# A change to a kernel

A Trainium2 kernel in Tile. Each change is traced through the code before it is run; then its result is given, and at the end why.

## The inputs

From the reference program:

~~~python
D_MODEL = 1024
BATCH = 1
SEQ = 512
DEPTH = 2
ATT_HEADS = 8
ATT_KV_HEADS = 2
HEAD_DIM = 64
IDX_HEADS = 8
IDX_DIM = 64
TOPK_MAX = 256
Q_BLOCK = 128
ROPE_THETA = 10000.0
RWKV_HEADS = 4
RWKV_HEAD = 64
RWKV_DECAY_LORA = 32
RWKV_A_LORA = 32
RWKV_MV_LORA = 32
RWKV_GATE_LORA = 64
RWKV_GN_EPS = 64e-5
GDN_HEADS = 4
GDN_HEAD = 64
GDN_CONV = 4
GDN_CHUNK = 64
D_FF = 2816
NORM_EPS = 1e-6
ATT_W = ATT_HEADS * HEAD_DIM
KV_W = ATT_KV_HEADS * HEAD_DIM
RWKV_W = RWKV_HEADS * RWKV_HEAD
GDN_W = GDN_HEADS * GDN_HEAD
MIX_W = ATT_W + RWKV_W + GDN_W
ATT_SPLITS = (ATT_W, KV_W, KV_W, IDX_HEADS * IDX_DIM, IDX_DIM, IDX_HEADS)
RWKV_SPLITS = (RWKV_W, RWKV_W, RWKV_W, RWKV_DECAY_LORA, RWKV_A_LORA, RWKV_GATE_LORA)
GDN_SPLITS = (GDN_W, GDN_W, GDN_W, GDN_W, GDN_HEADS, GDN_HEADS)
RWKV_IN = sum(RWKV_SPLITS)
GROUP_SPLITS = (sum(ATT_SPLITS), RWKV_IN, sum(GDN_SPLITS))
IN_W = sum(GROUP_SPLITS)
GRID_W = 64
CTX_LEN = 256
N_EVEN = (DEPTH + 1) // 2
N_ODD = DEPTH // 2
def setup_inputs(seed=0):
    out = dict(first_inputs(seed))
    for name, value in second_inputs(seed + 1).items():
        if name != "x":
            out[name + "_2"] = value
    return out
def setup_inputs(seed=0):
    import zlib
    import numpy as np
    out = dict(_drawn_inputs(seed))
    spreads = {}
    factors = {'att_q_norm': 8.0,
     'att_k_norm': 8.0,
     'rwkv_a0': 3.08,
     'rwkv_gn_w': 5.625,
     'rwkv_gn_b': 5.206,
     'rwkv_v0': 8.0,
     'rwkv_v_down': 7.233,
     'rwkv_v_up': 7.099,
     'gdn_o_norm': 4.679,
     'ctx_2': 6.401,
     'ada_b_2': 2.751,
     'norm1_g_2': 2.783,
     'norm2_g_2': 4.311,
     'q_norm_g_2': 8.0,
     'kv_norm_g_2': 8.0,
     'q_gain_2': 8.0,
     'k_gain_2': 8.0}
    for name, (base, spread) in spreads.items():
        noise = np.random.default_rng([zlib.crc32(name.encode()), seed]).standard_normal(out[name].shape)
        drawn = base * np.exp(spread * noise) if base else spread * noise
        out[name] = __import__('jax').numpy.asarray(drawn.astype(out[name].dtype))
    for name, factor in factors.items():
        out[name] = (out[name] * factor).astype(out[name].dtype)
    return out
~~~

## The kernel

This version passes the check below. Parts that the changes do not touch are left out, as marked.

~~~python
from contextlib import ExitStack, contextmanager
import math
import numpy as np
import concourse.bass as bass
import concourse.tile as tile
from concourse import mybir
from concourse._compat import with_exitstack
F32 = mybir.dt.float32
F32R = mybir.dt.float32r
I32 = mybir.dt.int32
BF16 = mybir.dt.bfloat16
AF = mybir.ActivationFunctionType
ALU = mybir.AluOpType
AX = mybir.AxisListType
D = 1024
T = 512
F = 2816
KD = D // 128
NF = F // 128
SL = 1024
EPS = 1e-6
# ... lines 22 to 28 stand in the diff
    same = (i[:, None] // 64) == (i[None, :] // 64)
    le = (i[:, None] <= i[None, :])
# ... lines 31 to 33 left out
    pos = np.arange(T, dtype=f)
# ... lines 35 to 62 left out
_PO = {}
# ... lines 64 to 78 left out
class Net:
    def __init__(self, ctx, tc, cst):
        self.ctx, self.tc, self.nc = ctx, tc, tc.nc
        nc = self.nc
        self.xp = ctx.enter_context(tc.tile_pool(name="xp", bufs=1))
        self.sm = ctx.enter_context(tc.tile_pool(name="sm", bufs=2))
        self.fp = ctx.enter_context(tc.tile_pool(name="fp", bufs=1))
        self.wraw = ctx.enter_context(tc.tile_pool(name="wraw", bufs=3))
        self.whi = ctx.enter_context(tc.tile_pool(name="whi", bufs=2))
        self.wlo = ctx.enter_context(tc.tile_pool(name="wlo", bufs=2))
        self.ps = ctx.enter_context(tc.tile_pool(name="ps", bufs=1, space=bass.MemoryType.PSUM))
        self.dr = ctx.enter_context(tc.tile_pool(name="dr", bufs=1, space=bass.MemoryType.DRAM))
        self.cst = self.xp.tile([128, _CN], F32, name="cst")
        self.reset = self.xp.tile([128, T], BF16, name="reset")
# ... lines 93 to 98 stand in the diff
    def phase(self):
        self.base += 400000
        self.next = {}
        self.tc.cur_priority = self.base
    @contextmanager
    def stream(self, tag, level):
        old, pri = self.tag, self.tc.cur_priority
        key = (tag, level)
        self.tag, self.tc.cur_priority = tag, self.next.get(key, self.base + int(level * 40000))
        yield
        self.next[key] = self.tc.cur_priority
        self.tag, self.tc.cur_priority = old, pri
    def c(self, name):
        o, n = _CO[name]
# ... lines 113 to 121 stand in the diff
    def slab(self, src, k, n):
        nc = self.nc
        raw = self.wraw.tile([128, SL], F32, tag="wraw", name="wraw")
        hi = self.whi.tile([128, SL], F32R, tag="whi", name="whi")
        lo = self.wlo.tile([128, SL], F32R, tag="wlo", name="wlo")
        nc.sync.dma_start(out=raw[:, :k * n].rearrange("p (k n) -> p k n", k=k), in_=src)
        nc.scalar.copy(out=hi[:, :k * n], in_=raw[:, :k * n])
# ... lines 129 to 136 left out
    def split(self, src, hi, lo):
        self.nc.scalar.copy(out=hi, in_=src)
        self.nc.vector.tensor_sub(out=lo, in0=src, in1=hi.bitcast(F32))
# ... lines 140 to 145 left out
        for _ in range(3):
# ... lines 147 to 150 left out
    def split_x(self, x, g):
        nc = self.nc
        hi, lo = [], []
# ... lines 154 to 171 left out
            nc.tensor.matmul(b[:, t * 128:(t + 1) * 128], lhsT=bc(rc[:, t:t + 1], [128, 128]), rhs=self.c("ident"),
                             start=(t == 0), stop=(t == nt - 1))
# ... lines 174 to 176 left out
    def sumsq(self, xs, w=T):
# ... lines 178 to 186 left out
    def split_mod(self, x, G, sh, w=T, tag="xs"):
        nc = self.nc
        _, r = self.rms(self.sumsq(x, w), "od", w // 128, EPS)
        per = T // w
        hi, lo = [], []
# ... lines 192 to 202 left out
    def ffn(self, x, xs, wg, wu, wd, scale):
        nc = self.nc
        xh, xl, r = xs
        hh, hl = [], []
        for f0 in range(0, NF, 2):
            tags = ("pj", "pj", "c", "c") if f0 % 4 == 0 else ("a", "a", "x", "x")
            pb = [[self.bank("pg", tags[2 * i + j]) for j in range(2)] for i in range(2)]
# ... lines 210 to 216 left out
            for i in range(2):
                t1, t2 = self.f("t1"), self.f("t2")
                if r is not None:
                    nc.vector.tensor_mul(out=t1, in0=pb[i][0], in1=r)
                    nc.scalar.activation(out=t1, in_=t1, func=AF.Silu)
                    nc.vector.tensor_mul(out=t2, in0=pb[i][1], in1=r)
                    nc.vector.tensor_mul(out=t2, in0=t1, in1=t2)
                else:
# ... lines 225 to 232 stand in the diff
        nc = self.nc
        nk = len(order)
        for half in range(2):
            pb = [self.bank(f"pd{d}", t) for d, t in enumerate(("a", "a", "x", "x") if (half == 0) == (first == "a") else ("pj", "pj", "c", "c"))]
# ... lines 237 to 248 left out
class Mix:
    def __init__(self, net, l, x, par, w_in, lup, v_down, v_up, w_out, vfirst, fill=lambda: None):
# ... lines 251 to 253 left out
        self.sm = net.sm
        (self.xh, self.xl, self.r), self.rc = net.split_x(x, self.p("mix_norm"))
        xd = n.dr.tile([128, KD, T], F32, name=f"xd{l}")
        for k in range(KD):
            nc.sync.dma_start(out=xd[:, k], in_=x[k])
        self.lp = net.xp.tile([128, 256], F32, tag="lp", name="lp")
        nc.scalar.dma_start(out=self.lp, in_=lup)
        if l:
            self.v_down, self.v_up = v_down, v_up
# ... lines 263 to 268 stand in the diff
            self.kr.append(self.rwkv_kr(0))
        with chain("x", 1):
            self.index_in()
        with chain("a"):
            self.kr.append(self.rwkv_kr(1))
# ... lines 274 to 304 stand in the diff
            for i in (4, 5, 6, 7):
                self.yh[i], self.yl[i] = n.f("yh", F32R), n.f("yl", F32R)
                n.split(self.y[i], self.yh[i], self.yl[i])
        x[:] = [n.f("x", tag="x") for _ in range(KD)]
        with n.stream("w", 5):
            for k in range(KD):
# ... lines 311 to 315 left out
    def proj_fm(self, c0, n=128):
        with self.n.stream("w", 2):
# ... lines 318 to 321 left out
            P = self.n.f("pz")
            self.nc.vector.tensor_mul(out=P[:n], in0=b[:n], in1=self.r[:n])
        return P
    def proj_tm(self, c0, evac, tiles=range(4)):
        with self.n.stream("w", 2):
            bs = [self.n.bank("pt") for _ in range(2)]
            for kh in range(2):
                wh, wl = self.n.slab(self.w_in[kh * 512:(kh + 1) * 512, c0:c0 + 256].rearrange("(k p) n -> p k n", p=128), 4, 256)
                for j, t in enumerate(tiles):
                    o = bs[j // 2][:, (j % 2) * 256:(j % 2 + 1) * 256]
                    for k in range(4):
                        kk = kh * 4 + k
                        ts = slice(t * 128, (t + 1) * 128)
# ... lines 335 to 343 left out
        self.nc.tensor.transpose(out, in_, self.n.c("ident")[:in_.shape[0], :in_.shape[0]])
# ... lines 345 to 351 left out
        nc.scalar.copy(out=self.xt, in_=b[:, :320].rearrange("p (t c) -> p t c", t=4))
    def rope_tables(self, g):
# ... lines 354 to 360 left out
        for h in range(2):
            o, s = slice(h * 32, h * 32 + 32), slice(32 - h * 32, 64 - h * 32)
            nc.gpsimd.tensor_mul(out=b[:, :, o], in0=sd[:, :, o], in1=bc(g3[:, :, s], [128, 4, 32]))
        return a, b
    def rope(self, x, a, b, nh, out):
        nc = self.nc
        x3 = x.rearrange("p (h c) -> p h c", h=nh)
        u3 = self.n.f("rpu")[:, :nh * 64].rearrange("p (h c) -> p h c", h=nh)
        w = lambda m: bc(m.rearrange("p (o c) -> p o c", o=1), [128, nh, m.shape[1]])
        for h in range(2):
            o, s = slice(h * 32, h * 32 + 32), slice(32 - h * 32, 64 - h * 32)
            nc.vector.tensor_mul(out=u3[:, :, o], in0=x3[:, :, s], in1=w(b[:, o]))
        nc.gpsimd.tensor_mul(out=out, in0=x3, in1=w(a))
        nc.vector.tensor_add(out=out, in0=out, in1=u3)
    def stack_q(self, x):
# ... lines 376 to 380 left out
        for e in range(2):
            q = self.n.f("qs", F32R)
            src = b[e * 64:(e + 1) * 64]
# ... lines 384 to 387 left out
    def proj_q(self, c0, tiles=range(4)):
# ... lines 389 to 393 left out
    def index_in(self):
        nc, n = self.nc, self.n
        sm = self.sm
# ... lines 397 to 437 left out
    def att_in(self):
        nc, n, sm = self.nc, self.n, self.sm
        kk, sq = n.f("kk"), n.f("ksq")
        self.v = n.f("v").rearrange("p (t c) -> p t c", t=4)
        def evac(t, b):
            nc.scalar.activation(out=kk[:, t * 128:(t + 1) * 128], in_=b[:, 0:128], func=AF.Copy, scale=self.rc[:, t:t + 1])
            nc.scalar.activation(out=self.v[:, t], in_=b[:, 128:256], func=AF.Copy, scale=self.rc[:, t:t + 1])
        self.proj_tm(592, evac)
        yield
        nc.scalar.activation(out=sq, in_=kk, func=AF.Square, scale=0.125)
        kss = n.s([128, 8], "kss", 1)
        nc.vector.tensor_reduce(out=kss, in_=sq.rearrange("p (h c) -> p h c", c=64), axis=AX.X, op=ALU.add)
        krs = n.rsqrt(kss, 8, EPS)
        ka, kb = self.rope_tables(self.p("k_norm"))
        b = [n.bank("kT") for _ in range(2)]
        for t in range(4):
            kr = n.f("kr")[:, :256].rearrange("p (g a c) -> p g a c", g=2, a=2)
            self.rope(kk[:, t * 128:(t + 1) * 128], ka[:, t], kb[:, t], 2, kr[:, :, 0, :])
            s = bc(krs[:, 2 * t:2 * t + 2].rearrange("p (g o) -> p g o", o=1), [128, 2, 64])
            nc.vector.tensor_mul(out=kr[:, :, 1, :], in0=kr[:, :, 0, :], in1=s)
            nc.gpsimd.tensor_copy(out=kr[:, :, 0, :], in_=kr[:, :, 1, :])
            for g in range(2):
                self.tr(b[g][:, t * 128:(t + 1) * 128], kr[:, g].rearrange("p a c -> p (a c)"))
        self.kh = [n.f(f"kh{g}", F32R) for g in range(2)]
        self.kl = [n.f(f"kl{g}", F32R) for g in range(2)]
        for g in range(2):
            n.split(b[g], self.kh[g], self.kl[g])
        self.qab = self.rope_tables(self.p("q_norm"))
        self.q = self.proj_q(848)
        qss = n.s([128, 32], "qss", 1)
        for t in range(4):
            sq = n.f("qsq")
            nc.scalar.activation(out=sq, in_=self.q[t], func=AF.Square, scale=0.125)
            nc.vector.tensor_reduce(out=qss[:, t * 8:(t + 1) * 8], in_=sq.rearrange("p (h c) -> p h c", c=64), axis=AX.X, op=ALU.add)
# ... lines 472 to 493 stand in the diff
                                               op0=ALU.add, op1=ALU.max, accum_out=mx[:, h:h + 1])
                c = slice(t * 8 + h, t * 8 + h + 1)
                hs = slice(h, h + 1)
                nc.vector.scalar_tensor_tensor(out=nb[:, hs], in0=mx[:, hs], scalar=-1.0, in1=qsc[:, c], op0=ALU.mult, op1=ALU.mult)
# ... lines 498 to 518 stand in the diff
        nc, n, sm = self.nc, self.n, self.sm
        n.uid += 1
        s1 = n.dr.tile([64, 2064], F32, name=f"s1_{n.uid}")
        s2 = n.dr.tile([2, 64, 256], F32, name=f"s2_{n.uid}")
# ... lines 523 to 526 left out
        for th in range(2):
# ... lines 528 to 538 left out
                                 in1=bc(X[:, s:s + 1, 0:m], [64, a, m]))
            nc.vector.tensor_add(out=X[:, s + 1:, 0:m], in0=X[:, s + 1:, 0:m], in1=tt)
        nc.vector.tensor_copy(out=x16[:, 1].rearrange("p (c r) -> p c r", c=16), in_=X.rearrange("p r c -> p c r"))
        q.dma_start(out=s2.rearrange("a p c -> p a c"), in_=x16)
        xs2 = n.f("xs16")
        X0, XT0 = self.half("X0"), self.half("XT0")
        m16 = n.c("m16").rearrange("p (o g c) -> p o g c", o=1, g=8)
        for a, t in enumerate((X0, XT0)):
            xs = xs2[:, a * 128:(a + 1) * 128].rearrange("p (i c) -> p i c", i=8)
            q.dma_start(out=xs, in_=s2[a].rearrange("(i g) (r c) -> g r i c", i=8, r=16))
            for th in range(2):
                nc.vector.tensor_mul(out=t[th].rearrange("p i (g c) -> p i g c", g=8),
                                     in0=bc(xs[:, th * 4:th * 4 + 4].rearrange("p i (o c) -> p i o c", o=1), [128, 4, 8, 16]),
                                     in1=bc(m16, [128, 4, 8, 16]))
        w2 = lambda m, k=2: bc(m.rearrange("p (o c) -> p o c", o=1), [128, k, m.shape[1]])
        for th in range(2):
            for e in range(2):
                L = G[th][e][:, :, 0:128]
                nc.vector.tensor_mul(out=L, in0=L, in1=w2(n.c("off16")))
# ... lines 558 to 564 left out
        ST = self.half("ST")
        prod(X0, lambda th, i: G[th][i % 2][:, i // 2, 0:128], lambda h, b: nc.scalar.copy(out=ST[h], in_=b))
        v = R
        for _ in range(3):
            w = self.half("v")
            prod(ST, v, lambda h, b: nc.vector.tensor_add(out=w[h], in0=b, in1=R[h]))
            v = w
        WU = self.half("WU")
        if beta is None:
            prod(XT0, v, lambda h, b: nc.scalar.copy(out=WU[h], in_=b))
        else:
            prod(XT0, v, lambda h, b: nc.vector.tensor_mul(
# ... lines 577 to 579 left out
        es = lambda e: slice(e * 64, e * 64 + 64)
        tok = lambda th, u: slice(th * 256 + u * 128, th * 256 + u * 128 + 128)
        bR = n.bank("bR")
        for th, u, e in blocks:
# ... lines 584 to 589 left out
        for th in range(2):
            nc.gpsimd.memset(M[th], 0.0)
            nc.gpsimd.memset(B[th], 0.0)
        for cp in range(2):
# ... lines 594 to 605 left out
            for th in range(2):
                for e in range(2):
                    v = lambda a: a[es(e), cp::2, es(e)]
                    src = lambda a: b[es(e), a * 256 + th * 128:a * 256 + (th + 1) * 128].rearrange("p (u k) -> p u k", u=2)
# ... lines 610 to 613 left out
        for th, u, e in blocks:
# ... lines 615 to 633 left out
        self.nc.scalar.copy(out=w.rearrange("p (i c) -> p i c", i=8), in_=bc(y.rearrange("p (i o) -> p i o", o=1), [128, 8, 64]))
# ... lines 635 to 643 left out
    def shifted(self, c0, j, out):
        nc = self.nc
        P = self.proj_fm(c0)
        nc.scalar.activation(out=out, in_=P, func=AF.Copy, scale=self.omu[:, j:j + 1])
        nc.vector.scalar_tensor_tensor(out=out[:, 1:T], in0=P[:, 0:T - 1], scalar=self.p("mu", j), in1=out[:, 1:T],
                                       op0=ALU.mult, op1=ALU.add)
        return out
    def rwkv_in(self):
        nc, n = self.nc, self.n
        c0 = self.c0r = 1360
        self.omu, self.oka = n.s([128, 7], "omu", 1), n.s([128, 2], "oka", 1)
        nc.vector.tensor_scalar(out=self.omu, in0=self.p("mu"), scalar1=-1.0, scalar2=1.0, op0=ALU.mult, op1=ALU.add)
        nc.vector.tensor_scalar(out=self.oka, in0=self.p("k_a"), scalar1=-1.0, scalar2=1.0, op0=ALU.mult, op1=ALU.add)
        lo = self.lo = n.f("lo")
        self.shifted(c0 + 768, 6, lo)
        nc.scalar.activation(out=lo[0:32], in_=lo[0:32], func=AF.Tanh)
        nc.scalar.activation(out=lo[64:128], in_=lo[64:128], func=AF.Sigmoid)
        self.vs = [self.shifted(c0 + 512 + hp * 128, 4 + hp, n.f(f"v{hp}", tag="ca"[hp])) for hp in range(2)]
# ... lines 662 to 687 left out
    def rwkv(self, hp):
        nc, n, c0, v = self.nc, self.n, self.c0r, self.vs[hp]
        k, r = self.kr[hp]
        z = []
        for j in (slice(0, 32), slice(32, 64), slice(64, 128)):
            b = n.bank("z")
            nc.tensor.matmul(b, lhsT=self.lp[j, hp * 128:(hp + 1) * 128], rhs=self.lo[j], start=True, stop=True)
            z.append(b)
        sg, a, g = n.f("sg"), n.f("a"), n.f("g")
        nc.scalar.activation(out=sg, in_=z[0], func=AF.Sigmoid, bias=self.p("w0", hp))
        nc.scalar.activation(out=a, in_=z[1], func=AF.Sigmoid, bias=self.p("a0", hp))
        nc.scalar.copy(out=g, in_=z[2])
        cs = n.f("cs")
        nc.vector.tensor_tensor_scan(out=cs, data0=n.reset, data1=sg, initial=0.0, op0=ALU.mult, op1=ALU.add)
        nc.vector.tensor_sub(out=sg, in0=cs, in1=sg)
        sq = n.f("sq")
        nc.scalar.activation(out=sq, in_=k, func=AF.Square, scale=self.p("k_k", hp))
# ... lines 705 to 707 left out
        nc.vector.scalar_tensor_tensor(out=kkn, in0=k, scalar=self.p("k_k", hp), in1=b, op0=ALU.mult, op1=ALU.mult)
# ... lines 709 to 721 left out
        AR = [n.f("AR").rearrange("p (u a c) -> p u a c", u=2, a=2) for _ in range(2)]
        hv = lambda x, th: x[:, th * 256:(th + 1) * 256].rearrange("p (u c) -> p u c", u=2)
        for th in range(2):
            nc.vector.scalar_tensor_tensor(out=AR[th][:, :, 0, :], in0=hv(kkn, th), scalar=-1.0, in1=hv(e1, th), op0=ALU.mult, op1=ALU.mult)
            nc.vector.tensor_mul(out=AR[th][:, :, 1, :], in0=hv(r, th), in1=hv(e3, th))
        be, ka = n.f("be"), n.f("ka")
# ... lines 728 to 736 left out
        R = self.half("R")
# ... lines 738 to 740 left out
        b8 = b.rearrange("p (i c) -> p i c", i=8)
        for th in range(2):
            nc.scalar.copy(out=R[th][:, :, 0:64], in_=b8[:, th * 4:th * 4 + 4])
        BH, KH, V = [n.f(nm).rearrange("p (i c) -> p i c", i=8) for nm in ("BH", "KH", "V")]
        nc.scalar.copy(out=BH, in_=self.to_tm(bh))
        nc.scalar.copy(out=KH, in_=self.to_tm(kh))
        nc.scalar.copy(out=V, in_=self.to_tm(v))
        mask = n.cst[:, _CO["strict"][0]:_CO["strict"][0] + 256]
        m2 = bc(mask.rearrange("p (o c) -> p o c", o=1), [128, 2, 256])
        GB, GK = [[[n.f(nm).rearrange("p (u c) -> p u c", u=2) for e in range(2)] for th in range(2)] for nm in ("GB", "GK")]
        for src, dst in ((be, GB), (ka, GK)):
            for th in range(2):
                for e in range(2):
                    es = slice(e * 64, e * 64 + 64)
                    b = n.bank("G")
                    for u in range(2):
                        t = th * 2 + u
                        nc.tensor.matmul(b[:, u * 256:(u + 1) * 256], lhsT=src[es, t * 128:(t + 1) * 128],
                                         rhs=AR[th][es, u].rearrange("p a c -> p (a c)"), start=(u == 0), stop=(u == 1))
                    nc.vector.tensor_mul(out=dst[th][e], in0=b.rearrange("p (u c) -> p u c", u=2), in1=m2)
        b = n.bank("LV")
        for i in range(8):
            th, u, e = i // 4, i // 2 % 2, i % 2
            nc.tensor.matmul(b[:, i * 64:(i + 1) * 64], lhsT=GK[th][e][:, u, 0:128], rhs=V[:, i], start=(i == 0), stop=(i == 7))
        b8 = b.rearrange("p (i c) -> p i c", i=8)
        for th in range(2):
            nc.scalar.copy(out=R[th][:, :, 64:128], in_=b8[:, th * 4:th * 4 + 4])
        b = n.bank("YE")
        for i in range(8):
            th, u, e = i // 4, i // 2 % 2, i % 2
            nc.tensor.matmul(b[e * 64:(e + 1) * 64, (th * 2 + u) * 128:(th * 2 + u + 1) * 128], lhsT=V[:, i], rhs=GK[th][e][:, u, 128:256],
                             start=(i < 2), stop=(i > 5))
        YE = n.f("YE")
        nc.scalar.copy(out=YE, in_=b)
        RT = n.f("RT")
        for th in range(2):
            nc.gpsimd.tensor_copy(out=hv(RT, th), in_=AR[th][:, :, 1, :])
        bY = yield from self.core(GB, R, BH, RT, pc, (KH, V))
        y0, y = n.f("y0"), n.f("y")
        nc.vector.tensor_add(out=y0, in0=bY, in1=YE)
        b = n.bank("cen")
        nc.tensor.matmul(b, lhsT=n.c("cen"), rhs=y0, start=True, stop=True)
        nc.scalar.copy(out=y, in_=b)
        sq = n.f("sq")
        nc.scalar.activation(out=sq, in_=y, func=AF.Square)
        rs = n.rsqrt(self.compact(sq, "sel64"), 8, 64e-5)
        nc.vector.tensor_mul(out=y, in0=y, in1=self.spread(rs))
        nc.scalar.activation(out=y, in_=y, func=AF.Identity, scale=self.p("gn_w", hp), bias=self.p("gn_b", hp))
        nc.vector.tensor_add(out=y, in0=y, in1=bon)
        self.y[4 + hp] = n.f("yo", tag="xs")
        nc.vector.tensor_mul(out=self.y[4 + hp], in0=y, in1=g)
    def conv(self, c0, j, name):
        nc = self.nc
        P = self.proj_fm(c0)
        o, t = self.n.f(name), self.n.f("cv")
        nc.scalar.activation(out=t, in_=P, func=AF.Copy, scale=self.p("conv", 18 + j))
        for i in range(3):
            d = 3 - i
            nc.vector.scalar_tensor_tensor(out=t[:, d:T], in0=P[:, 0:T - d], scalar=self.p("conv", i * 6 + j), in1=t[:, d:T],
                                           op0=ALU.mult, op1=ALU.add)
# ... lines 801 to 803 left out
    def gdn_in(self):
        nc, n, sm = self.nc, self.n, self.sm
# ... lines 806 to 828 left out
    def gdn(self, hp):
        nc, n, sm, c0, g, eg = self.nc, self.n, self.sm, self.c0g, self.gg, self.eg
        hs = slice(2 * hp, 2 * hp + 2)
# ... lines 832 to 839 left out
        for src in (k, q):
# ... lines 841 to 854 left out
        for j, (src, sc) in enumerate(((k, rk), (q, rq))):
# ... lines 856 to 860 left out
        R = self.half("R")
        KH = n.f("KH").rearrange("p (i c) -> p i c", i=8)
# ... lines 863 to 865 left out
        for th in range(2):
            nc.vector.tensor_mul(out=R[th][:, :, 0:64], in0=b[:, th * 4:th * 4 + 4], in1=w8(kgs[:, th * 4:th * 4 + 4]))
        b = self.to_tm(v)
        for th in range(2):
# ... lines 870 to 872 left out
        for th in range(2):
# ... lines 874 to 878 left out
            for e in range(2):
# ... lines 880 to 888 left out
                es = slice(e * 64, e * 64 + 64)
# ... lines 890 to 895 left out
        nc.scalar.copy(out=w.rearrange("p (t e c) -> p t e c", t=4, e=2),
                              in_=bc(g[:, :, hs].rearrange("p t (e o) -> p t e o", o=1), [128, 4, 2, 64]))
# ... lines 898 to 902 left out
        bY = yield from self.core(GA, R, KH, qg, pc, beta=self.beta[:, :, hs].rearrange("p t (e o) -> p t e o", o=1))
        y = n.f("y")
        nc.scalar.copy(out=y, in_=bY)
        sq = n.f("sq")
# ... lines 907 to 913 stand in the diff
        self.n, self.tc, self.nc, self.par = net, net.tc, net.nc, par
        self.sm = net.sm
        self.tr = lambda out, in_: self.nc.tensor.transpose(out, in_, net.c("ident")[:in_.shape[0], :in_.shape[0]])
# ... lines 917 to 919 left out
    def ada(self, w, l):
# ... lines 921 to 931 left out
                raw = [n.wraw.tile([128, SL], F32, tag="wraw", name="wraw") for _ in range(2)]
# ... lines 933 to 947 left out
        G = n.xp.tile([128, 3, 8], F32, name=f"G{l}")
        for i, (c, j, nm) in enumerate(((0, 1, "norm1_g"), (0, 4, "norm2_g"), (1, 1, "norm1_g"))):
# ... lines 950 to 954 left out
    def proj(self, w, c0, m, hi, lo, width=T):
# ... lines 956 to 961 left out
    def gained(self, xs, g, w):
        nc, n = self.nc, self.n
        hs, ls = [], []
# ... lines 965 to 973 left out
    def latent_kv(self, w_in, hi, lo, w, pe):
# ... lines 975 to 982 left out
        nc.scalar.copy(out=t[:32, :w], in_=b[:32, :w])
# ... lines 984 to 986 left out
        nc.scalar.copy(out=pe, in_=b[:, 0:w // 4].rearrange("p (t c) -> p t c", c=32))
        rc, _ = n.rms(n.sumsq(ckv, w), "okv", w // 128, EPS)
# ... lines 989 to 995 stand in the diff
        cw = self.p("conv_w")
        nc.scalar.activation(out=t, in_=P, func=AF.Copy, scale=cw[:, 4 + j:5 + j])
        for i, to, fr in ((0, slice(1, T), slice(0, T - 1)), (2, slice(0, T - 1), slice(1, T))):
            nc.vector.scalar_tensor_tensor(out=t[:, to], in0=P[:, fr], scalar=cw[:, i * 4 + j:i * 4 + j + 1], in1=t[:, to],
                                           op0=ALU.mult, op1=ALU.add)
        nc.vector.tensor_mul(out=t, in0=t, in1=gate)
        return t
    def rope32(self, dst, src, t, nh):
# ... lines 1004 to 1009 left out
        for a in range(2):
            for b in range(2):
                nc.vector.tensor_mul(out=u[:, :, a, b], in0=s5[:, :, a, 1 - b], in1=bc(sn[:, :, a, b], [128, nh, 8]))
        nc.vector.tensor_mul(out=dst, in0=src, in1=bc(cos2[:, t:t + 1], [128, nh, 32]))
        nc.vector.tensor_add(out=dst, in0=dst, in1=u.rearrange("p h a b c -> p h (a b c)"))
# ... lines 1015 to 1020 stand in the diff
        with n.stream("c", 0):
            ct = [n.f("ctx") for _ in range(4)]
            for k in range(4):
                nc.sync.dma_start(out=ct[k].rearrange("p (k c) -> p k c", k=2), in_=ctx[:, 2 * k:2 * k + 2])
# ... lines 1025 to 1030 stand in the diff
            cq = [n.f("cq") for _ in range(3)]
            for j in range(3):
                nc.scalar.copy(out=cq[j], in_=self.proj(w_in, j * 128, 128, hh, hl))
            qrc, _ = n.rms(n.sumsq(cq), "oq", 4, EPS)
            qh, ql = self.gained(cq, self.p("q_norm_g"), T)
            lat[0], krc[0] = self.latent_kv(w_in, hh, hl, T, pe[:, 0:4])
        with n.stream("w", 3):
            ys.append(conv(0))
        with n.stream("c", 0):
# ... lines 1040 to 1045 left out
            for hp in range(4):
                wh, wl = n.slab(w_uq[:, hp * 192:(hp + 1) * 192].rearrange("(k p) n -> p k n", p=128), 3, 192)
                for th in range(2):
                    b = n.bank("q96")
                    for tt in range(2):
                        ts = slice((2 * th + tt) * 128, (2 * th + tt + 1) * 128)
# ... lines 1052 to 1071 left out
            nc.vector.tensor_scalar(out=qsc, in0=n.rsqrt(qss, 32, EPS), scalar1=96 ** -0.5, scalar2=None, op0=ALU.mult)
            pess = n.s([128, 6], "pess", 1)
            sq = n.f("pesq")[:, :192].rearrange("p (t c) -> p t c", t=6)
            nc.scalar.activation(out=sq, in_=pe, func=AF.Square, scale=96 ** -0.5)
            nc.vector.tensor_reduce(out=pess, in_=sq, axis=AX.X, op=ALU.add)
            nc.vector.tensor_mul(out=pe, in0=pe, in1=bc(kg[:, 64:96].rearrange("p (o c) -> p o c", o=1), [128, 6, 32]))
# ... lines 1078 to 1084 stand in the diff
                for t in range(6):
                    (lh, ll), ts = lat[t // 4], slice((t % 4) * 128, (t % 4 + 1) * 128)
                    b = n.bank("kv")
                    for k in range(2):
                        nc.tensor.matmul(b, lhsT=lh[k][:, ts], rhs=wh[:, k], start=(k == 0), stop=False)
                        nc.tensor.matmul(b, lhsT=lh[k][:, ts], rhs=wl[:, k], start=False, stop=False)
                        nc.tensor.matmul(b, lhsT=ll[k][:, ts], rhs=wh[:, k], start=False, stop=(k == 1))
                    b3 = b.rearrange("p (h a c) -> p h a c", h=4, a=2)
                    for a, d in enumerate((kn, V)):
                        nc.scalar.activation(out=d[t][:, half * 4:half * 4 + 4], in_=b3[:, :, a], func=AF.Copy,
                                             scale=krc[t // 4][:, t % 4:t % 4 + 1])
# ... lines 1096 to 1105 left out
        yh, yl = [None] * 8, [None] * 8
# ... lines 1107 to 1110 left out
        def keys(hp):
            Qs, Ks = [], []
            for e in range(2):
                b = n.bank("qT", "x")
                for t in range(4):
                    self.tr(b[:96, t * 128:(t + 1) * 128], q[hp][t // 2][:, t % 2, e])
                Qs.append((n.f("Qh", F32R)[:96], n.f("Ql", F32R)[:96]))
                n.split(b[:96], *Qs[e])
            k2 = []
            for th in range(3):
                k2.append(n.f("k2", tag="c")[:, 0:384].rearrange("p (t h c) -> p t h c", t=2, h=2))
                for tt in range(2):
                    t = 2 * th + tt
                    rs = krs[:, t, 2 * hp:2 * hp + 2].rearrange("p (h o) -> p h o", o=1)
                    nc.vector.tensor_mul(out=k2[th][:, tt, :, 0:64], in0=kn[t][:, 2 * hp:2 * hp + 2], in1=bc(rs, [128, 2, 64]))
                    nc.gpsimd.tensor_mul(out=k2[th][:, tt, :, 64:96], in0=bc(per[:, t:t + 1], [128, 2, 32]), in1=bc(rs, [128, 2, 32]))
            for e in range(2):
                b = n.bank("kT", "x")
                for t in range(4):
                    self.tr(b[:96, t * 128:(t + 1) * 128], k2[t // 2][:, t % 2, e])
                Ks.append((n.f("Kh", F32R)[:96], n.f("Kl", F32R)[:96]))
                n.split(b[:96], *Ks[e])
            b = n.bank("kT", "x")
            for e in range(2):
                for t in range(2):
                    self.tr(b[:96, (2 * e + t) * 128:(2 * e + t + 1) * 128], k2[2][:, t, e])
            Kc = (n.f("Kh", F32R)[:96], n.f("Kl", F32R)[:96])
            n.split(b[:96], *Kc)
            return Qs, [[Ks[e], tuple(k[:, e * 256:(e + 1) * 256] for k in Kc)] for e in range(2)]
        def attend(hp, Qs, Ks, t):
            ts = slice(t * 128, (t + 1) * 128)
            pT = [[None] * 2 for _ in range(2)]
            for e in range(2):
# ... lines 1144 to 1156 left out
                nc.vector.scalar_tensor_tensor(out=m[:, 3:4], in0=m[:, 2:3], scalar=-1.0, in1=c, op0=ALU.mult, op1=ALU.mult)
                ps = []
                for s, w in enumerate((T, 256)):
                    p = n.f("p2", tag="w")
                    nc.scalar.activation(out=p[:, :w], in_=bs[s][:, :w], func=AF.Exp, bias=m[:, 3:4], scale=c, accum_out=se[:, s:s + 1])
# ... lines 1162 to 1168 stand in the diff
                    for i in range(w // 128):
                        nc.tensor.matmul(b[:, i * 128:(i + 1) * 128], lhsT=ps[s][:, i * 128:(i + 1) * 128], rhs=dg,
                                         start=(i == 0), stop=(i == w // 128 - 1))
                    pT[e][s] = n.f("pT2", tag="c")
                    (nc.scalar.copy if s else nc.vector.tensor_copy)(out=pT[e][s][:, :w], in_=b[:, :w])
# ... lines 1174 to 1178 left out
            n.split(o[:, 0:128], yh[hp][:, ts], yl[hp][:, ts])
        with n.stream("a", 1):
            sets = [keys(0)]
            for hp in range(4):
                yh[hp], yl[hp] = n.f("yh", F32R, "xs"), n.f("yl", F32R, "xs")
# ... lines 1184 to 1191 stand in the diff
        hh, hl, _ = n.split_mod(x, self.G[1][:, 0], self.mv(1, 0))
        dh, dl = n.slab(cd.rearrange("(k p) n -> p k n", p=128), 2, 512)
        A = []
        for g in range(4):
            for t in range(4):
                ts = slice(t * 128, (t + 1) * 128)
                b = n.bank("f1", "pcaca"[len(A) % 5] + ("j" if len(A) % 5 == 0 else ""))
                for k in range(2):
# ... lines 1200 to 1206 stand in the diff
        Fh, Fl = [None] * 8, [None] * 8
        for half in range(2):
            banks = [n.bank("f2", tg) for tg in (("pj", "pj", "c", "c") if half == 0 else ("a", "a", "x", "x"))]
# ... lines 1210 to 1248 left out
        P = lambda nm: par[:, _PO[nm][0]:_PO[nm][0] + 8]
# ... lines 1250 to 1275 left out
        for nm in ("w0", "a0", "k_k", "k_a", "r_k", "gn_w", "gn_b"):
            d[nm] = fm(i[f"rwkv_{nm}"][l])
        par.append(np.concatenate([d[k] for k, _ in _PF], 1))
    A, R = 1352, 1352 + 896
# ... lines 1280 to 1314 left out
~~~

## The check

Each version is built for the chip and then run in the instruction-level simulator with its race detector on. The run must end, and the outputs must be finite and agree with the reference within bounds. A version can fail by a data race, a semaphore race, a deadlock, NaN or inf, wrong values, a read of memory that it has not written, or a refusal by the build. The simulator fills memory that was never written with NaN and refuses most reads of bytes that still belong to an earlier tile. Tile gives a tile its slot at its first write; tiles of one tag take their slots in the order in which the code first writes them, while other ready work may be reordered; a deadlock over slots is found when the kernel is built.

## Change 1, to the kernel above

~~~diff
--- before.py
+++ after.py
@@ -22,7 +22,7 @@
 DEC = math.exp(-0.5)
 BIG = 1e30
 SEL = -3e38
-NXS, NC, NA, NW = 16, 24, 20, 6
+BUFS = {"xs": 16, "x": 8, "w": 4, "c": 17, "a": 15, "g": 14}
 BANKS = {"pj": 2, "c": 2, "a": 2, "x": 2}
 def _const_table():
     i = np.arange(128)
@@ -93,6 +93,7 @@
         nc.gpsimd.memset(self.reset, 1.0)
         nc.gpsimd.memset(self.reset[:, 0:T:64], 0.0)
         self.uid = 0
+        self.tags = ["cag"[i % 3] for i in range(36)] + ["c"] * 5 + ["a"] * 3
         self.tag = "w"
         self.base = 0
         self.next = {}
@@ -113,9 +114,9 @@
         return self.cst[:, o:o + n]
     def f(self, name="f", dt=F32, tag=None):
         tag = tag or self.tag
-        return self.fp.tile([128, T], dt, tag=tag, name=name, bufs={"xs": NXS, "c": NC, "a": NA, "w": NW, "x": KD}[tag])
+        return self.fp.tile([128, T], dt, tag=tag, name=name, bufs=BUFS[tag])
     def bank(self, name="bank", tag=None):
-        tag = tag or ("pj" if self.tag == "w" else self.tag)
+        tag = tag or {"w": "pj", "g": "x"}.get(self.tag, self.tag)
         return self.ps.tile([128, 512], F32, tag=tag, name=name, bufs=BANKS[tag])
     def s(self, shape, name, bufs=2):
         return self.sm.tile(shape, F32, tag=f"{self.tag}_{name}", name=name, bufs=bufs)
@@ -225,8 +226,7 @@
                     nc.scalar.activation(out=t1, in_=pb[i][0], func=AF.Silu)
                     nc.vector.tensor_mul(out=t2, in0=pb[i][1], in1=t1)
                 for l in (hh, hl):
-                    n = len(hh) + len(hl)
-                    l.append(self.f("h", F32R, "a" if n % 2 == 0 and n < 2 * NA else "c"))
+                    l.append(self.f("h", F32R, self.tags[len(hh) + len(hl)]))
                 self.split(t2, hh[-1], hl[-1])
         self.down(x, hh, hl, wd, list(range(NF)), scale)
     def down(self, x, hh, hl, w, order, scale, first="a"):
@@ -263,6 +263,10 @@
         self.kr = []
         self.y, self.yh, self.yl = [None] * 8, [None] * 8, [None] * 8
         chain = lambda tag="c", level=0: n.stream(tag, level)
+        def go(part, tag="c", level=0):
+            with n.stream(tag, level):
+                next(part, None)
+        r0, r1, g0, g1, at = self.rwkv(0), self.rwkv(1), self.gdn(0), self.gdn(1), self.att_in()
         self.misc()
         with chain():
             self.rwkv_in()
@@ -274,31 +278,27 @@
         with chain("x", 1):
             for t in range(1, 4):
                 self.index(t)
-        def go(part, tag="c", level=0):
-            with n.stream(tag, level):
-                return next(part, True)
-        r0, r1, g0, g1, at = self.rwkv(0), self.rwkv(1), self.gdn(0), self.gdn(1), self.att_in()
         go(r0)
         go(r1, "a")
+        go(at, "g", 1)
         with chain():
             self.gdn_in()
         go(g0)
-        go(at, "a", 3)
         go(r0)
+        go(at, "g", 1)
+        go(g1, "a")
         go(r1, "a")
         go(g0)
-        go(at, "a", 3)
-        go(g1)
+        go(g1, "a")
+        with chain("g", 1):
+            self.att(0, "x", "x")
+            self.att(1, "x", "x")
         go(g0)
-        with chain("a", 3):
-            self.att(0)
-        go(g1)
-        with chain("a", 3):
-            self.att(1)
-        go(g1)
-        with chain("a", 3):
-            for t in range(2, 4):
-                self.att(t)
+        go(g1, "a")
+        with chain("g", 1):
+            self.att(2, "x", "pj")
+            self.att(3, "x", "pj")
+            self.att_out()
         with n.stream("w", 4):
             fill()
         with n.stream("c", 1):
@@ -472,22 +472,28 @@
         qrs = n.rsqrt(qss, 32, EPS)
         self.qsc = n.s([128, 32], "qsc", 1)
         nc.vector.tensor_scalar(out=self.qsc, in0=qrs, scalar1=0.125, scalar2=None, op0=ALU.mult)
+        self.o = []
+    def att_out(self):
+        n = self.n
         for i in range(4):
             self.yh[i], self.yl[i] = n.f(f"yh{i}", F32R, "xs"), n.f(f"yl{i}", F32R, "xs")
-    def att(self, t):
+            for t in range(4):
+                ts = slice(t * 128, (t + 1) * 128)
+                n.split(self.o[t][:, i * 128:(i + 1) * 128], self.yh[i][:, ts], self.yl[i][:, ts])
+    def att(self, t, sb, pb):
         nc, n, sm = self.nc, self.n, self.sm
         self.rope(self.q[t], self.qab[0][:, t], self.qab[1][:, t], 8, self.q[t].rearrange("p (h c) -> p h c", h=8))
         qs = self.stack_q(self.q[t])
         w = (t + 1) * 128
         mx, nb, se, ri = [n.s([128, 8], f"sx{j}") for j in range(4)]
-        o = n.bank("o", "x")
+        o = n.bank("o", pb)
         qsc = self.qsc
         for g in range(2):
-            p = [n.f("p") for _ in range(4)]
-            dg = [n.s([128, 128], "dg", 4) for _ in range(4)]
+            p = [n.f("p", tag="x") for _ in range(4)]
+            dg = [n.sm.tile([128, 128], F32, tag="dg", name="dg", bufs=4) for _ in range(4)]
             for r in range(4):
                 h = g * 4 + r
-                b = n.bank("s")
+                b = n.bank("s", sb)
                 nc.tensor.matmul(b[:, :w], lhsT=qs[h], rhs=self.kh[g][:, :w], start=True, stop=False)
                 nc.tensor.matmul(b[:, :w], lhsT=qs[h], rhs=self.kl[g][:, :w], start=False, stop=True)
                 nc.vector.tensor_tensor_reduce(out=p[r][:, :w], in0=b[:, :w], in1=self.msk[t], scale=1.0, scalar=-3e38,
@@ -498,21 +504,21 @@
                 nc.scalar.activation(out=p[r][:, :w], in_=p[r][:, :w], func=AF.Exp, bias=nb[:, hs],
                                      scale=qsc[:, c], accum_out=se[:, hs])
                 nc.vector.reciprocal(out=ri[:, hs], in_=se[:, hs])
-                nc.vector.tensor_scalar(out=dg[r], in0=n.c("ident"), scalar1=ri[:, hs], scalar2=None, op0=ALU.mult)
+                nc.scalar.activation(out=dg[r], in_=n.c("ident"), func=AF.Copy, scale=ri[:, hs])
             for s in range(t + 1):
-                b = n.bank("pT", "x")
+                b = n.bank("pT", pb)
                 for r in range(4):
                     nc.tensor.matmul(b[:, r * 128:(r + 1) * 128], lhsT=p[r][:, s * 128:(s + 1) * 128], rhs=dg[r],
                                      start=(r == 0), stop=(r == 3))
-                pT = n.f("pT")
+                pT = n.f("pT", tag="x")
                 (nc.scalar.copy if s % 2 else nc.vector.tensor_copy)(out=pT, in_=b)
                 for e in range(2):
                     nc.tensor.matmul(o[e * 64:(e + 1) * 64, g * 256:(g + 1) * 256],
                                      lhsT=self.v[:, s, g * 64:g * 64 + 64],
                                      rhs=pT.rearrange("p (a e q) -> p a e q", a=2, e=2)[:, :, e, :],
                                      start=(s == 0 and g == 0), stop=(s == t and g == 1))
-        for i in range(4):
-            n.split(o[:, i * 128:(i + 1) * 128], self.yh[i][:, t * 128:(t + 1) * 128], self.yl[i][:, t * 128:(t + 1) * 128])
+        self.o.append(n.f("oe"))
+        nc.scalar.copy(out=self.o[t], in_=o)
     def half(self, name):
         return [self.n.f(name).rearrange("p (i c) -> p i c", i=4) for _ in range(2)]
     def core(self, G, R, KH, RT, PC, extra=None, beta=None):
@@ -907,7 +913,7 @@
         nc.scalar.activation(out=sq, in_=y, func=AF.Square)
         rs = n.rsqrt(self.compact(sq, "sel64"), 8, EPS)
         nc.vector.scalar_tensor_tensor(out=y, in0=y, scalar=self.p("o_norm", 0), in1=self.spread(rs), op0=ALU.mult, op1=ALU.mult)
-        self.y[6 + hp] = n.f("yo", tag="xs" if hp == 0 else "c")
+        self.y[6 + hp] = n.f("yo", tag="xs")
         nc.vector.tensor_mul(out=self.y[6 + hp], in0=y, in1=z)
 class Block2:
     def __init__(self, net, par):
@@ -989,7 +995,7 @@
         return self.gained(ckv, self.p("kv_norm_g"), w), rc
     def conv(self, w_in, hh, hl, j):
         nc, n = self.nc, self.n
-        gate, P, t = [n.f(nm) for nm in ("gate", "cz", "cv")]
+        gate, P, t = n.f("gate"), n.f("cz"), n.f("cv", tag="g")
         nc.scalar.copy(out=gate, in_=self.proj(w_in, 672 + j * 128, 128, hh, hl))
         nc.scalar.copy(out=P, in_=self.proj(w_in, 672 + 512 + j * 128, 128, hh, hl))
         nc.vector.tensor_mul(out=P, in0=self.proj(w_in, 672 + 1024 + j * 128, 128, hh, hl), in1=P)
@@ -1015,6 +1021,7 @@
     def mla(self, x, ctx, w_in, w_uq, w_ukv, w_o):
         nc, n, sm = self.nc, self.n, self.sm
         G, mv = self.G[0], self.mv
+        xd = n.dr.tile([128, KD, T], F32, name="xd2")
         px = n.xp.tile([128, 12, 32], F32, tag="px", name="px")
         pe, per = px[:, 0:6], px[:, 6:12]
         lat, krc = [None] * 2, [None] * 2
@@ -1025,6 +1032,8 @@
             ch, cl, _ = n.split_mod([ct[k // 2][:, (k % 2) * 256:(k % 2 + 1) * 256] for k in range(KD)], G[:, 2], mv(0, 0, 1), 256, "c")
             lat[1], krc[1] = self.latent_kv(w_in, ch, cl, 256, pe[:, 4:6])
         hh, hl, _ = n.split_mod(x, G[:, 0], mv(0, 0))
+        for k in range(KD):
+            nc.sync.dma_start(out=xd[:, k], in_=x[k])
         conv = lambda j: self.conv(w_in, hh, hl, j)
         ys = []
         with n.stream("a", 0):
@@ -1078,7 +1087,7 @@
             for t in range(4):
                 self.rope32(per[:, t:t + 1], pe[:, t:t + 1], t, 1)
             nc.vector.tensor_copy(out=per[:, 4:6], in_=pe[:, 4:6])
-            kn, V = [[n.f(nm).rearrange("p (h c) -> p h c", h=8) for _ in range(6)] for nm in ("kn", "V")]
+            kn, V = [[n.f(nm, tag=tg).rearrange("p (h c) -> p h c", h=8) for _ in range(6)] for nm, tg in (("kn", "c"), ("V", "x"))]
             kss = n.s([128, 48], "kss2", 1)
             for half in range(2):
                 wh, wl = n.slab(w_ukv[:, half * 512:(half + 1) * 512].rearrange("(k p) n -> p k n", p=128), 2, 512)
@@ -1162,7 +1171,7 @@
                     ps.append(p)
                 nc.vector.tensor_add(out=se[:, 2:3], in0=se[:, 0:1], in1=se[:, 1:2])
                 nc.vector.reciprocal(out=se[:, 3:4], in_=se[:, 2:3])
-                dg = n.s([128, 128], "dg", 4)
+                dg = n.sm.tile([128, 128], F32, tag="dg", name="dg", bufs=4)
                 nc.vector.tensor_scalar(out=dg, in0=n.c("ident"), scalar1=se[:, 3:4], scalar2=None, op0=ALU.mult)
                 for s, w in enumerate((T, 256)):
                     b = n.bank("pT2", "pj")
@@ -1184,8 +1193,12 @@
                 for t in range(4):
                     attend(hp, *sets[hp], t)
                     if t == 0 and hp < 3:
-                        sets.append(keys(hp + 1))
+                        with n.stream("ga"[hp % 2], 1):
+                            sets.append(keys(hp + 1))
+        x[:] = [n.f("x", tag="x") for _ in range(KD)]
         with n.stream("w", 4):
+            for k in range(KD):
+                nc.sync.dma_start(out=x[k], in_=xd[:, k])
             n.down(x, yh, yl, w_o, [4, 5, 6, 7, 0, 1, 2, 3], mv(0, 2), "p")
     def fourier(self, x, cd, ct, w_f):
         nc, n = self.nc, self.n
@@ -1200,7 +1213,7 @@
                     nc.tensor.matmul(b, lhsT=hh[2 * g + k][:, ts], rhs=dh[:, k], start=(k == 0), stop=False)
                     nc.tensor.matmul(b, lhsT=hh[2 * g + k][:, ts], rhs=dl[:, k], start=False, stop=False)
                     nc.tensor.matmul(b, lhsT=hl[2 * g + k][:, ts], rhs=dh[:, k], start=False, stop=(k == 1))
-                tag = "c" if len(A) < 12 else "a"
+                tag = "c" if len(A) < 8 else "a" if len(A) < 15 else "g"
                 a, c = n.f("Ah", F32R, tag), n.f("Al", F32R, tag)
                 n.split(b, a, c)
                 A.append((a, c))
~~~

### Trace

1. Hunks in diff order.
 - The constants become `BUFS`: xs 16, x 8, w 4 (was 6), c 17 (was 24), a 15 (was 20), g 14 (new).
 - `self.tags` is a 44-entry list.
 - `f` reads `BUFS[tag]`. `bank` sends stream "g" to the PSUM tag "x".
 - `ffn` takes its h tags from `self.tags`.
 - `Mix` moves `go` and the generators up, runs att in "g" and `g1` in "a", and adds `att_out`.
 - `att` puts p and pT in "x", gives banks by parameter, shares the `dg` tag, builds `dg` on the scalar engine, and keeps `oe` tiles.
 - The gdn `yo` goes to "xs". Block2 `conv` puts `cv` in "g".
 - `mla` saves x to `xd2` and reloads it. kn goes to "c" and V to "x". Keys alternate between "g" and "a".
 - `fourier` tags A as c, a, g.

2. Space. Before: 16+24+20+6+8 = 74 tiles of 512 fp32. After: 16+8+4+17+15+14 = 74. The large pool does not grow. `dg` was `a_dg` in both users with 4 buffers and is now `dg` with 4. The remaining new `sm` tags under "g" and "a" are narrow. No build refusal over space is visible.

3. `ffn`. The index is `len(hh) + len(hl)`, taken before the append: 0, 1, ..., 43. `["cag"[i % 3] for i in range(36)]` gives 12 of each; then 5 c and 3 a follow. Totals are c 17, a 15, g 12, against 17, 15, 14. Indices and slots close. The t1/t2 pair fits in four w slots, even with one further long-lived tile there.

4. `fourier`. A has 4×4 = 16 entries of two tiles. Eight entries in c take 16 of 17, seven in a take 14 of 15, one in g takes 2 of 14. This closes.

5. New operand: `nc.scalar.activation(out=dg[r], in_=n.c("ident"), func=AF.Copy, scale=ri[:, hs])`. `ri` is a [128,1] pointer scale that `reciprocal` wrote just before; source and destination are SBUF. The same form, Copy with a [128,1] scale, stands in `att_in`. Legal, and the semaphore to the scalar engine comes from Tile.

6. Slots of "g" in `att`. At t=0, live tiles are v 1, kh/kl 4, q 4, and the two rope tables (one each if the omitted body gives one tile per table): 11. `rpu` makes 12 and is released; two `qs` make 13. Each t frees q[t] and adds one `oe`, so the count stays level. Within 14. In tag x, four p and a pT fit if the masks are elsewhere; the lines that make `self.msk` are left out, so that stays open.

7. Does the smaller "a" still hold what `rwkv(1)` needs? `go(r1, "a")` enters `n.stream("a", 0)`, so each untagged `n.f` of `rwkv` takes tag "a", now 15 slots. The printed lines give these tiles, in code order of first writes, and their last readers:
 - `g`: written by `nc.scalar.copy(out=g, in_=z[2])`, last read by the final `tensor_mul(out=self.y[4 + hp], in0=y, in1=g)`. 1 tile.
 - `AR`: two tiles, last read by `nc.gpsimd.tensor_copy(out=hv(RT, th), in_=AR[th][:, :, 1, :])`. 2.
 - `R = self.half("R")`: two tiles, passed to `core`. 2.
 - `BH`, `KH`, `V`: all passed to `core`. 3.
 - `GB`: `[[[n.f(nm)... for e in range(2)] for th in range(2)] ...]`, four tiles, passed to `core`. 4.
 - `GK`: four tiles, read by LV and YE. 4.

8. Walk the `(be, GB), (ka, GK)` loop. Before any of it, g, AR, R, BH, KH, V hold 8. First trip: GB[0][0] makes 9. Fourth trip: GB[1][1] makes 12. Seventh trip: GK[1][0] makes 15. Last trip: GK[1][1] needs a sixteenth. Releasing `be` after GB, and `ka` after the last G matmul into PSUM, is already granted; neither is in the count. `bon` is also read at the end, but its creation is omitted, so it is not counted either. Sixteen is therefore a lower bound against 15.

9. Can any of the 15 be released first?
 - g waits for the end of the generator. R, BH, KH, V and GB wait for `core`, whose R is complete only after `R[th][:, :, 64:128]` is copied from bank LV.
 - AR[0] and AR[1] wait for the write to RT. RT is first written after GK and YE in tag a, and tiles of one tag are first written in code order, so RT cannot overtake GK[1][1].
 - GK[0][0] needs both its LV and its YE matmuls. These might be reordered ahead as ready work, so the banks decide. "a" has `BANKS["a"]` = 2, in order G ×8, LV, YE. The eighth G bank is full and waits to be evacuated into GK[1][1]. LV can take the other bank, but matmuls i=5 and i=7 (th=1, e=1) read GK[1][1], so LV stays held. YE then has no bank, and no GK tile completes its reads.

10. The cycle: GK[1][1] needs a slot; a slot needs a GK tile finished by YE; YE needs a bank; the banks are held by the last G, which waits for GK[1][1], and by LV, which also reads GK[1][1]. Other streams do not hold these tiles, so no other ready work frees one. The old `NA` of 20 gave the sixteenth tile room.

11. Stream "c" with `rwkv(0)` has the same 16 plus possibly `bon`, against 17: tight but not shown to fail. `g1` moving to "a" adds further load later; its body is mostly omitted.

12. Remaining places. In `mla`, `xd2` is stored from x before V takes the x slots, and x is reloaded before `down`; Tile orders tile and DRAM accesses, so no race is visible. `conv` puts four `ys` in g and keys(1) ten tiles: at most 14. The c count around kn, q and the context latents depends on omitted lines.

13. Weighing: the cycle in step 10 holds on every schedule, since it rests on a demand of at least 16 tiles against 15 slots with no early release. It is met when the kernel is built, ahead of any numerical result. The open doubts on x and c would also show as slot deadlocks. The forecast is a deadlock over slots of tag "a" in `rwkv(1)`.

Verdict before the run: it deadlocks (chance of passing: 8 in 100).

### Result

The version deadlocked.

~~~text
DeadlockException: Deadlock detected!
Tile GK_3887 (needed by I-3913, InstTensorTensor from kernel.py::766) is waiting for a slot of tag 'a' of pool 'fp' (bufs=15); all of that tag's slots are held by AR_3835, AR_3836, BH_3861, GB_3882, GB_3883, GB_3884, GB_3885, GK_3886, KH_3862, R_3852, R_3853, V_3863, bon_3823, g_3782, ka_3842.
Tile G_3918 (needed by I-3919, InstMatmult from kernel.py::764) is waiting for a slot of tag 'a' of pool 'ps' (bufs=2); all of that tag's slots are held by G_3910, G_3914.
Tile v_3632 (needed by I-3639, InstTensorTensor from kernel.py::576) is waiting for a slot of tag 'c' of pool 'fp' (bufs=17); all of that tag's slots are held by BH_3474, GB_3495, GB_3496, GB_3497, GB_3498, KH_3475, RT_3557, R_3465, R_3466, ST_3618, ST_3619, V_3476, XT0_3606, XT0_3607, YE_3555, bon_3436, g_3395.
Tile pz_4905 (needed by I-4906, InstTensorTensor from kernel.py::323) is waiting for a slot of tag 'w' of pool 'fp' (bufs=4); all of that tag's slots are held by pz_4335, pz_4376, pz_4417, pz_4458.
Tile pf_4962 (needed by I-4963, InstMatmult from kernel.py::135) is waiting for a slot of tag 'pj' of pool 'ps' (bufs=2); all of that tag's slots are held by pf_4880, pf_4921.
Tile wraw_6612 (needed by I-6614, InstDMACopy from kernel.py::940) is waiting for a slot of tag 'wraw' (without tag= or offset=, a tile's tag is its name) of pool 'wraw' (bufs=3); all of that tag's slots are held by wraw_6603, wraw_6604, wraw_6611.
Tile s_6338 (needed by I-6339, InstMatmult from kernel.py::497) is waiting for a slot of tag 'x' of pool 'ps' (bufs=2); all of that tag's slots are held by s_6322, s_6330.
If the tiles on a line above must be live at the same time, raise bufs= for their tag or give some of them another tag.
  line 1323, in kernel: with tile.TileContext(nc) as tc:
~~~

## Trying a fix

Steps 7 to 10 found the tag 'a' fault: GK_3887 finds all 15 slots held, bon_3823 and ka_3842 included. Step 11's doubt is real too: v_3632 finds 17 'c' slots held. GB, GK and YE can use the still empty "g"; both second halves must precede gdn tiles.

~~~diff
--- before.py
+++ after.py
@@ -282,11 +282,11 @@
         go(r1, "a")
         go(at, "g", 1)
+        go(r0)
+        go(r1, "a")
         with chain():
             self.gdn_in()
         go(g0)
-        go(r0)
         go(at, "g", 1)
         go(g1, "a")
-        go(r1, "a")
         go(g0)
         go(g1, "a")
@@ -754,5 +754,5 @@
         mask = n.cst[:, _CO["strict"][0]:_CO["strict"][0] + 256]
         m2 = bc(mask.rearrange("p (o c) -> p o c", o=1), [128, 2, 256])
-        GB, GK = [[[n.f(nm).rearrange("p (u c) -> p u c", u=2) for e in range(2)] for th in range(2)] for nm in ("GB", "GK")]
+        GB, GK = [[[n.f(nm, tag="g").rearrange("p (u c) -> p u c", u=2) for e in range(2)] for th in range(2)] for nm in ("GB", "GK")]
         for src, dst in ((be, GB), (ka, GK)):
             for th in range(2):
@@ -777,5 +777,5 @@
             nc.tensor.matmul(b[e * 64:(e + 1) * 64, (th * 2 + u) * 128:(th * 2 + u + 1) * 128], lhsT=V[:, i], rhs=GK[th][e][:, u, 128:256],
                              start=(i < 2), stop=(i > 5))
-        YE = n.f("YE")
+        YE = n.f("YE", tag="g")
         nc.scalar.copy(out=YE, in_=b)
         RT = n.f("RT")
~~~

In "g", five tiles kept by rwkv(0) and eight of rwkv(1) make 13 of 14. In "a", the solve in core drops to 12 held tiles plus two v, within 15; "c" has more room. Space is unchanged. The remaining risks are the left-out bodies of core and gdn, which must now live in 15 and 17 slots, and the untested counts in mla. They keep the chance near even. Chance of passing: 42 in 100.

The patched version passed the check.

The patched version passes the check, so these slot counts close; it was not run on a chip. The patch cures the fault and keeps `BUFS`. Its cost is in the order: `GB`, `GK` and `YE` take "g" slots ahead of attention, and the second halves of `rwkv` come before the gdn tiles. The count of 13 of 14 in "g" leaves out the `YE` of `rwkv(1)`: its first write, `nc.scalar.copy(out=YE, in_=b)`, comes after the YE matmuls, the last readers of the `GK` tiles, so it does not raise the 13. "both second halves must precede gdn tiles" is not proven: it guesses at left-out lines, and no run tested that hunk alone.

## Why change 1 failed

The check's rule is that a tile's first write needs a free slot of its tag. Every tile that a later, still blocked instruction reads keeps its slot. The change cut tag `a` from 20 to 15 and `c` from 24 to 17, while `rwkv` kept its live set. The earlier 20 and 24 slots protected these lines.

On a chip. The build stops while the instructions are being ordered, so no program exists and nothing reaches a chip.

The trace in hindsight. The cause was right: more live tiles in `a` than 15 slots. Steps 7 and 8 decided it.

Step 8: "Seventh trip: GK[1][0] makes 15" is false of the run, though it holds for the tiles that the step counts; with bon and ka held, the first GK already makes 15, and the sixth trip blocks. The release of ka that the step grants never comes, since the last G matmul has no bank.

Step 9: "The eighth G bank is full" is false; `G_3918` has no bank. "LV can take the other bank" is false too, since the G banks of the sixth and seventh trips hold both.

Step 10: "held by the last G, which waits for GK[1][1], and by LV" is false; `G_3910` and `G_3914` hold them. Step 13's "the cycle in step 10 holds on every schedule" is false with it; only the demand of at least 16 tiles against 15 slots stands.

Step 11 left `c` "not shown to fail"; it fails too, at the first `v`. Steps 6 and 12 left counts open on left-out lines. The patched version keeps the slot numbers of every tag and passes, so those counts close in it.

To carry over. When a change lowers `bufs` for a tag or sends more tiles to it, count the tiles still live at each first write in that tag, including sources such as ka that later matmuls must still read, and do so for every tag that runs the same code. A tile written early but read late, such as XT0, belongs in the count.
